# A change to a kernel

A Trainium2 kernel in raw Bass. Each change is traced through the code before it is run; then its result is given, and at the end why.

## The reference

~~~python
import jax, jax.numpy as jnp
from jax import lax
import numpy as np
D_MODEL = 1024
BATCH = 1
SEQ = 256
DEPTH = 2
N_MIXERS = 2
N_HEADS = 16
N_KV_HEADS = 4
HEAD_DIM = D_MODEL // N_HEADS
GROUP = N_HEADS // N_KV_HEADS
QKV_DIM = (N_HEADS + 2 * N_KV_HEADS) * HEAD_DIM
WINDOW = 128
BLOCK = 128
ROPE_THETA = 10000.0
CONV_WIDTH = 31
CONV_HALF = CONV_WIDTH // 2
D_FF = 3584
N_EXPERTS = 8
TOP_K = 2
LN_EPS = 1e-5
N_EVEN = (DEPTH + 1) // 2
N_ODD = DEPTH // 2
DN_ALPHA = (2 * DEPTH) ** 0.25
DN_BETA = (8 * DEPTH) ** -0.25
NEG_INF = -1e30
kernel_name = 'hybrid_swa_conformer_moe_deepnorm'
def layer_norm(x, g, b):
    xf = x.astype(jnp.float32)
    mu = jnp.mean(xf, axis=-1, keepdims=True)
    var = jnp.mean(jnp.square(xf - mu), axis=-1, keepdims=True)
    y = (xf - mu) * lax.rsqrt(var + LN_EPS) * g.astype(jnp.float32) + b.astype(jnp.float32)
    return y.astype(x.dtype)
def rope(t, cos, sin):
    tf = t.astype(jnp.float32)
    t1, t2 = jnp.split(tf, 2, axis=-1)
    rot = jnp.concatenate([-t2, t1], axis=-1)
    return (tf * cos[None, :, None, :] + rot * sin[None, :, None, :]).astype(t.dtype)
def windowed_gqa(x, w_qkv, sink, w_o):
    B, S, _ = x.shape
    nb = S // BLOCK
    qkv = x @ w_qkv
    q, k, v = jnp.split(qkv, [N_HEADS * HEAD_DIM, (N_HEADS + N_KV_HEADS) * HEAD_DIM], axis=-1)
    q = q.reshape(B, S, N_HEADS, HEAD_DIM)
    k = k.reshape(B, S, N_KV_HEADS, HEAD_DIM)
    v = v.reshape(B, S, N_KV_HEADS, HEAD_DIM)
    pos = jnp.arange(S, dtype=jnp.float32)
    inv_freq = ROPE_THETA ** (-jnp.arange(0, HEAD_DIM, 2, dtype=jnp.float32) / HEAD_DIM)
    ang = pos[:, None] * inv_freq[None, :]
    ang = jnp.concatenate([ang, ang], axis=-1)
    cos, sin = jnp.cos(ang), jnp.sin(ang)
    q = rope(q, cos, sin).reshape(B, nb, BLOCK, N_KV_HEADS, GROUP, HEAD_DIM)
    k = rope(k, cos, sin)
    def band(t):
        tp = jnp.pad(t, ((0, 0), (BLOCK, BLOCK), (0, 0), (0, 0)))
        tp = tp.reshape(B, nb + 2, BLOCK, N_KV_HEADS, HEAD_DIM)
        return jnp.concatenate([tp[:, :-2], tp[:, 1:-1], tp[:, 2:]], axis=2)
    kb, vb = band(k), band(v)
    s = jnp.einsum('bnqkgd,bnjkd->bnkgqj', q, kb).astype(jnp.float32) * (HEAD_DIM ** -0.5)
    blk = jnp.arange(nb)[:, None, None] * BLOCK
    qpos = blk + jnp.arange(BLOCK)[None, :, None]
    kpos = blk - BLOCK + jnp.arange(3 * BLOCK)[None, None, :]
    valid = (jnp.abs(kpos - qpos) <= WINDOW) & (kpos >= 0) & (kpos < S)
    s = jnp.where(valid[None, :, None, None], s, NEG_INF)
    sk = sink.astype(jnp.float32).reshape(N_KV_HEADS, GROUP)[None, None, :, :, None, None]
    m = jnp.maximum(jnp.max(s, axis=-1, keepdims=True), sk)
    p = jnp.exp(s - m)
    p = p / (jnp.sum(p, axis=-1, keepdims=True) + jnp.exp(sk - m))
    o = jnp.einsum('bnkgqj,bnjkd->bnqkgd', p.astype(vb.dtype), vb)
    return o.reshape(B, S, N_HEADS * HEAD_DIM) @ w_o
def conformer_conv(x, pw1_w, pw1_b, dw_w, dw_b, norm_g, norm_b, pw2_w, pw2_b):
    h = x @ pw1_w + pw1_b
    a, g = jnp.split(h, 2, axis=-1)
    h = a * jax.nn.sigmoid(g)
    h = lax.conv_general_dilated(
        h, dw_w[:, None, :].astype(h.dtype), window_strides=(1,),
        padding=[(CONV_HALF, CONV_HALF)],
        dimension_numbers=('NWC', 'WIO', 'NWC'),
        feature_group_count=D_MODEL) + dw_b
    h = jax.nn.silu(layer_norm(h, norm_g, norm_b))
    return h @ pw2_w + pw2_b
def swiglu(x, w_gate, w_up, w_down):
    return (jax.nn.silu(x @ w_gate) * (x @ w_up)) @ w_down
def moe_swiglu(x, router, w_gate, w_up, w_down):
    B, S, D = x.shape
    xt = x.reshape(B * S, D)
    logits = (xt @ router).astype(jnp.float32)
    top_v, top_i = lax.top_k(logits, TOP_K)
    gates = jax.nn.softmax(top_v, axis=-1)
    combine = jnp.sum(jax.nn.one_hot(top_i, N_EXPERTS, dtype=jnp.float32) * gates[..., None], axis=1)
    y = jnp.zeros((B * S, D), jnp.float32)
    for e in range(N_EXPERTS):
        y = y + combine[:, e:e + 1] * swiglu(xt, w_gate[e], w_up[e], w_down[e]).astype(jnp.float32)
    return y.astype(x.dtype).reshape(B, S, D)
def setup_inputs(seed: int = 0) -> dict:
    key = jax.random.key(seed)
    ks = jax.random.split(key, 24)
    f32 = jnp.float32
    def nrm(k, shape, scale):
        return jax.random.normal(k, shape, f32) * scale
    d_in = D_MODEL ** -0.5
    w_qk = nrm(ks[1], (N_EVEN, D_MODEL, (N_HEADS + N_KV_HEADS) * HEAD_DIM), d_in)
    w_v = nrm(ks[2], (N_EVEN, D_MODEL, N_KV_HEADS * HEAD_DIM), d_in * DN_BETA)
    return {
        'x': jax.random.normal(ks[0], (BATCH, SEQ, D_MODEL), f32),
        'attn_w_qkv': jnp.concatenate([w_qk, w_v], axis=-1),
        'attn_sink': nrm(ks[3], (N_EVEN, N_HEADS), 0.5),
        'attn_w_o': nrm(ks[4], (N_EVEN, N_HEADS * HEAD_DIM, D_MODEL), d_in * DN_BETA),
        'conv_pw1_w': nrm(ks[5], (N_ODD, D_MODEL, 2 * D_MODEL), d_in),
        'conv_pw1_b': nrm(ks[6], (N_ODD, 2 * D_MODEL), 0.02),
        'conv_dw_w': nrm(ks[7], (N_ODD, CONV_WIDTH, D_MODEL), CONV_WIDTH ** -0.5),
        'conv_dw_b': nrm(ks[8], (N_ODD, D_MODEL), 0.02),
        'conv_norm_g': 1.0 + nrm(ks[9], (N_ODD, D_MODEL), 0.02),
        'conv_norm_b': nrm(ks[10], (N_ODD, D_MODEL), 0.02),
        'conv_pw2_w': nrm(ks[11], (N_ODD, D_MODEL, D_MODEL), d_in * DN_BETA),
        'conv_pw2_b': nrm(ks[12], (N_ODD, D_MODEL), 0.02),
        'ffn_w_gate': nrm(ks[13], (N_EVEN, D_MODEL, D_FF), d_in),
        'ffn_w_up': nrm(ks[14], (N_EVEN, D_MODEL, D_FF), d_in),
        'ffn_w_down': nrm(ks[15], (N_EVEN, D_FF, D_MODEL), D_FF ** -0.5 * DN_BETA),
        'moe_router': nrm(ks[16], (N_ODD, D_MODEL, N_EXPERTS), d_in),
        'moe_w_gate': nrm(ks[17], (N_ODD, N_EXPERTS, D_MODEL, D_FF), d_in),
        'moe_w_up': nrm(ks[18], (N_ODD, N_EXPERTS, D_MODEL, D_FF), d_in),
        'moe_w_down': nrm(ks[19], (N_ODD, N_EXPERTS, D_FF, D_MODEL), D_FF ** -0.5 * DN_BETA),
        'ln_mix_g': 1.0 + nrm(ks[20], (DEPTH, D_MODEL), 0.02),
        'ln_mix_b': nrm(ks[21], (DEPTH, D_MODEL), 0.02),
        'ln_ffn_g': 1.0 + nrm(ks[22], (DEPTH, D_MODEL), 0.02),
        'ln_ffn_b': nrm(ks[23], (DEPTH, D_MODEL), 0.02),
    }
def reference(x, attn_w_qkv, attn_sink, attn_w_o, conv_pw1_w, conv_pw1_b, conv_dw_w, conv_dw_b,
              conv_norm_g, conv_norm_b, conv_pw2_w, conv_pw2_b, ffn_w_gate, ffn_w_up, ffn_w_down,
              moe_router, moe_w_gate, moe_w_up, moe_w_down, ln_mix_g, ln_mix_b, ln_ffn_g, ln_ffn_b):
    for i in range(DEPTH):
        j = i // N_MIXERS
        if i % N_MIXERS == 0:
            mix = windowed_gqa(x, attn_w_qkv[j], attn_sink[j], attn_w_o[j])
        else:
            mix = conformer_conv(x, conv_pw1_w[j], conv_pw1_b[j], conv_dw_w[j], conv_dw_b[j],
                                 conv_norm_g[j], conv_norm_b[j], conv_pw2_w[j], conv_pw2_b[j])
        x = layer_norm(DN_ALPHA * x + mix, ln_mix_g[i], ln_mix_b[i])
        if i % 2 == 0:
            ffn = swiglu(x, ffn_w_gate[j], ffn_w_up[j], ffn_w_down[j])
        else:
            ffn = moe_swiglu(x, moe_router[j], moe_w_gate[j], moe_w_up[j], moe_w_down[j])
        x = layer_norm(DN_ALPHA * x + ffn, ln_ffn_g[i], ln_ffn_b[i])
    return x
_drawn_inputs = setup_inputs
def setup_inputs(seed=0):
    import zlib
    import numpy as np
    out = dict(_drawn_inputs(seed))
    spreads = {}
    factors = {'attn_sink': 34.743,
     'conv_pw1_b': 8.0,
     'conv_dw_b': 6.663,
     'conv_norm_g': 8.0,
     'conv_norm_b': 22.55,
     'conv_pw2_b': 2.709}
    for name, (base, spread) in spreads.items():
        noise = np.random.default_rng([zlib.crc32(name.encode()), seed]).standard_normal(out[name].shape)
        drawn = base * np.exp(spread * noise) if base else spread * noise
        out[name] = __import__('jax').numpy.asarray(drawn.astype(out[name].dtype))
    for name, factor in factors.items():
        out[name] = (out[name] * factor).astype(out[name].dtype)
    return out
~~~

## The kernel

This version passes the check below. Parts that the changes do not touch are left out, as marked.

~~~python
from contextlib import ExitStack
import concourse.bass as bass
from concourse import mybir
import numpy as np
P = 128
D = 1024
T = 256
TT = T // P
KT = D // P
HEADS, KV, HD = 16, 4, 64
PAIRS = HEADS // 2
QT = PAIRS + KV // 2
TAPS, HALF_TAPS = 31, 15
FF = 3584
FB = FF // 512
EXPERTS = 8
BANK = 512
PANEL = 2048
RAW, SPLIT = 7, 3
# ... lines 20 to 26 stand in the diff
N_FFN = N_WO + 4
N_PW1 = N_FFN + PER_FFN
N_PW2 = N_PW1 + 8
N_MOE = N_PW2 + 4
# ... lines 31 to 36 left out
def build(nc, x, attn_w_qkv, attn_sink, attn_w_o, conv_pw1_w, conv_pw1_b, conv_dw_w, conv_dw_b,
# ... lines 38 to 44 left out
    def sb(name, shape, dt=fp32, where=ctx):
        return where.enter_context(nc.sbuf_tensor(name, shape, dt))
    def sem(name):
        return ctx.enter_context(nc.semaphore(name))
    with ctx:
# ... lines 50 to 63 left out
        psum = ctx.enter_context(nc.psum_tensor("psum", [P, 8, BANK], fp32))
# ... lines 65 to 87 left out
        hT_hi = sb("hT_hi", [P, TT, 4, P], f32r)
        hT_lo = sb("hT_lo", [P, TT, 4, P], f32r)
        conv = ExitStack()
        conv_rows = sb("conv_rows", [40, P], where=conv)
        tap_rows = sb("tap_rows", [32, D], where=conv)
        conv_cols = sb("conv_cols", [P, 40], where=conv)
        taps = sb("taps", [P, KT, 32], where=conv)
        sig = sb("sig", [P, 4, T], where=conv)
        glu = sb("glu", [P, KT, T + 2 * HALF_TAPS + 2], where=conv)
        cv = sb("cv", [P, KT, T], where=conv)
        cv_sq = sb("cv_sq", [P, KT, T], where=conv)
# ... lines 99 to 104 stand in the diff
        xg_hi = sb("xg_hi", [P, KT, T], f32r)
        xg_lo = sb("xg_lo", [P, KT, T], f32r)
        ye_hi = sb("ye_hi", [P, TT, D], f32r)
        ye_lo = sb("ye_lo", [P, TT, D], f32r)
        y_acc = sb("y_acc", [P, TT, D])
        router_x = y_acc[:, :, :].rearrange("p t d -> p (t d)").rearrange("p (k t) -> p k t", k=KT)
        pick = sb("pick", [P, TT, T], f32r)
        pickT = sb("pickT", [P, TT, T], f32r)
# ... lines 113 to 119 left out
        combine = sb("combine", [P, TT, EXPERTS + 1])
# ... lines 121 to 127 left out
        lo_ready = sem("lo_ready")
        panel_used = sem("panel_used")
# ... lines 130 to 140 left out
        tile_summed = sem("tile_summed")
# ... lines 142 to 148 left out
        pT_psum, pT_act, pT_dve = sem("pT_psum"), sem("pT_act"), sem("pT_dve")
        o_psum, o_hi, o_lo = sem("o_psum"), sem("o_hi"), sem("o_lo")
        silu_done, h_ready = sem("silu_done"), sem("h_ready")
        hT_psum, hT_hi_ready, hT_lo_ready = sem("hT_psum"), sem("hT_hi_ready"), sem("hT_lo_ready")
# ... lines 153 to 159 stand in the diff
        act_out, z_hi, z_lo = sem("act_out"), sem("z_hi"), sem("z_lo")
        x_scaled = sem("x_scaled")
        logits_psum, gate_arg_ready, gate_exp_ready = sem("logits_psum"), sem("gate_arg_ready"), sem("gate_exp_ready")
# ... lines 163 to 166 left out
        xg_psum, xg_hi_ready, xg_lo_ready = sem("xg_psum"), sem("xg_hi_ready"), sem("xg_lo_ready")
        ye_hi_ready, ye_lo_ready = sem("ye_hi_ready"), sem("ye_lo_ready")
        pickT_psum, pickT_ready = sem("pickT_psum"), sem("pickT_ready")
        scattered, y_added = sem("scattered"), sem("y_added")
# ... lines 171 to 190 left out
        def ffn_panels():
            for j in range(FB):
# ... lines 193 to 195 left out
                if j:
                    for half in range(2):
                        yield "down", j - 1, half
            for half in range(2):
                yield "down", FB - 1, half
        FFN_AT = {what: k for k, what in enumerate(ffn_panels())}
# ... lines 202 to 208 stand in the diff
            return ap.rearrange("p (h s d) -> p h s d", s=2, d=HD // 2)
        def rope_table(col, tt, n):
            t = consts[:, col + tt * 32:col + tt * 32 + 32]
            return t.unsqueeze(1).unsqueeze(1).broadcast_to([P, n, 2, 32]) if col == C_COS else \
                t.unsqueeze(1).broadcast_to([P, n, 32])
        block = ctx.enter_context(nc.Block())
        @block.sync
        def _(sp):
            def load(n0, e, dst_src):
                if n0 >= RAW:
                    sp.wait_ge(lo_ready, number(n0 - RAW + 1, e))
                for dst, src in dst_src:
                    sp.dma_start(dst, src).then_inc(landed[n0 % RAW], 16)
# ... lines 222 to 260 left out
        def _(pool):
# ... lines 262 to 269 left out
            for c in range(3):
                for tt in range(TT):
# ... lines 272 to 281 left out
                    nc.gpsimd.tensor_tensor(o, a, b, ALU.add).then_inc(rope_added, 1)
# ... lines 283 to 290 left out
            nc.gpsimd.memset(glu[:, :, :], 0.0).then_inc(pads_zero, 1)
            nc.gpsimd.memset(tap_rows[:, :], 0.0).then_inc(pads_zero, 1)
            nc.gpsimd.memset(mean_w[:, :], 1.0 / D).then_inc(pads_zero, 1)
            pool.wait_ge(pads_zero, 2)
            pool.dma_start(tap_rows[0:TAPS, :], conv_dw_w[0]).then_inc(conv_in, 16)
            for at, vec in ((0, conv_pw1_b), (16, conv_dw_b), (24, conv_norm_g), (32, conv_norm_b)):
                rows = vec.shape[1] // P
                pool.dma_start(conv_rows[at:at + rows, :], vec[0].rearrange("(r c) -> r c", c=P)).then_inc(conv_in, 16)
# ... lines 299 to 302 left out
            pool.wait_ge(xT_psum, 12)
            nc.gpsimd.tensor_scalar(X[:, :, :], X[:, :, :], ALPHA, None, ALU.mult).then_inc(x_scaled, 1)
            pool.wait_ge(x_scaled, 1)
# ... lines 306 to 311 stand in the diff
            load_norm(3, ln_ffn_g[1], ln_ffn_b[1])
            nc.gpsimd.memset(ye_hi[:, :, :].bitcast(fp32), 0.0).then_inc(ye_hi_ready, 1)
            nc.gpsimd.memset(ye_lo[:, :, :].bitcast(fp32), 0.0).then_inc(ye_lo_ready, 1)
            nc.gpsimd.memset(pickT[:, :, :].bitcast(fp32), 0.0).then_inc(pickT_ready, 1)
            nc.gpsimd.memset(slot[:, :, :], -1.0).then_inc(moe_zero, 1)
            nc.gpsimd.memset(combine[:, :, :], 0.0).then_inc(moe_zero, 1)
            pool.wait_ge(logits_psum, 1)
            nc.gpsimd.memset(y_acc[:, :, :], 0.0).then_inc(y_added, 1)
            root(3)
        @block.scalar
        def _(act):
            def round_panel(n0, e=None):
                act.wait_ge(landed[n0 % RAW], landed_at(n0, e))
                if n0 >= SPLIT:
                    act.wait_ge(panel_used, number(n0 - SPLIT + 1, e))
                nc.scalar.activation(w_hi[:, n0 % SPLIT, :], raw[:, n0 % RAW, :], ACT.Copy).then_inc(hi_ready, 1)
# ... lines 328 to 345 left out
            for s in range(PAIRS + 2):
# ... lines 347 to 362 left out
                if s >= 2:
                    j = s - 2
                    act.wait_ge(o_psum, j + 1)
                    nc.scalar.activation(xT_hi[:, j, :], bank(6 + j % 2, 0, T), ACT.Copy).then_inc(o_hi, 1)
# ... lines 367 to 369 left out
            def swiglu(first, e, nt, q0):
                def q(j):
                    return number_of(q0 + j, FB, e)
                def panel(kind, j, half):
                    if e is None and kind == "gate" and j == 0 and half == 0:
                        return
                    round_panel(first + FFN_AT[kind, j, half], e)
# ... lines 377 to 380 left out
                for j in range(FB):
# ... lines 382 to 388 left out
                    act.wait_ge(panel_used, number(first + FFN_AT["gate", j, 1] + 1, e))
                    if e is not None or j:
                        act.wait_ge(h_ready, q(j))
                    nc.scalar.activation(h_silu[:, 0:nt, :], psum[:, 0:nt, :], ACT.Silu).then_inc(silu_done, 1)
                    if e is not None and j == 1:
# ... lines 394 to 396 left out
                    if j:
                        panel("down", j - 1, 0)
                        panel("down", j - 1, 1)
# ... lines 400 to 409 stand in the diff
                    copy_gathered(e + 1, 3)
                    act.wait_ge(panel_used, number(first + PER_FFN, e))
                    nc.scalar.activation(ye_hi[:, 0:nt, :].rearrange("p s (k n) -> p (s k) n", k=2),
                                         psum[:, 4:4 + 2 * nt, :], ACT.Copy).then_inc(ye_hi_ready, 1)
            def copy_gathered(turn, i):
                act.wait_ge(xg_psum, turn * 4 + (i + 1))
                nc.scalar.activation(xg_hi[:, 2 * i:2 * i + 2, :].rearrange("p k t -> p (k t)"),
                                     bank(gather_bank(turn, i)),
                                     ACT.Copy).then_inc(xg_hi_ready, 1)
# ... lines 419 to 421 left out
            nc.scalar.activation(conv_cols[:, :], bank(0, 0, 40), ACT.Copy).then_inc(taps_ready, 1)
            nc.scalar.activation(taps[:, :, :].rearrange("p k t -> p (k t)"), bank(1, 0, KT * 32),
                                 ACT.Copy).then_inc(taps_ready, 1)
            round_panel(N_PW1 + 1)
            round_xT(2)
            act.wait_ge(taps_ready, 2)
            for n in range(N_PW1 + 2, N_PW1 + 8):
                round_panel(n)
                if n in (N_PW1 + 2, N_PW1 + 6):
                    c = (n - N_PW1) // 4
                    act.wait_ge(panel_used, n)
                    if c:
                        act.wait_ge(glu_done, 4)
                    for m in range(4):
                        col = 8 + 4 * c + m
                        nc.scalar.activation(sig[:, m, :], bank(4 + m, 0, T), ACT.Sigmoid,
                                             bias=conv_cols[:, col:col + 1]).then_inc(sig_done, 1)
            for t, m in enumerate(PE_TILES):
                def diagonal(i, tap, group):
# ... lines 441 to 443 left out
                    nc.scalar.activation(diag[:, i, :], ident, ACT.Copy, scale=tap).then_inc(diag_ready, 1)
# ... lines 445 to 449 left out
            for t, m in enumerate(PE_TILES):
                act.wait_ge(diag_used, 32 * (t + 1))
                nc.scalar.activation(cv[:, m, :], bank(t, 0, T), ACT.Identity,
                                     bias=conv_cols[:, 16 + m:17 + m]).then_inc(conv_act, 1)
# ... lines 454 to 489 left out
        def _(dve):
# ... lines 491 to 495 left out
            def rest_panel(n0, e=None):
                dve.wait_ge(hi_ready, number(n0 + 1, e))
                if n0 >= SPLIT:
                    dve.wait_ge(panel_used, number(n0 - SPLIT + 1, e))
                nc.vector.tensor_tensor(w_lo[:, n0 % SPLIT, :], raw[:, n0 % RAW, :],
                                        w_hi[:, n0 % SPLIT, :].bitcast(fp32), ALU.subtract).then_inc(lo_ready, 1)
# ... lines 502 to 534 left out
            for s in range(PAIRS + 3):
                if s < PAIRS:
# ... lines 537 to 548 left out
                    first = (2 * (s // 4)) * 4 + s % 4
# ... lines 550 to 581 left out
            def layer_norm(i, mix, alpha, wait_tile):
                halves = [slice(512 * k, 512 * k + 512) for k in range(2)]
                dve.wait_ge(gb_in, 32 * (i + 1))
                for tt in range(TT):
                    wait_tile(tt)
                    for k, s in enumerate(halves):
                        nc.vector.scalar_tensor_tensor(X[:, tt, s], X[:, tt, s], alpha, mix(tt, k),
                                                       ALU.mult, ALU.add).then_inc(dve_done, 1)
# ... lines 590 to 596 left out
                    nc.vector.tensor_scalar(var_eps[:, tt:tt + 1], mean_var[:, tt, 1:2], LN_EPS, None,
                                            ALU.add).then_inc(var_ready, 1)
                    for k, s in enumerate(halves):
                        nc.vector.scalar_tensor_tensor(X[:, tt, s], X[:, tt, s], mean_var[:, tt, 0:1],
                                                       ln_gb[:, 0, s], ALU.subtract, ALU.mult).then_inc(dve_done, 1)
                        steps[0] += 1
                    dve.wait_ge(rstd_ready, 2 * i + tt + 1)
                    for k, s in enumerate(halves):
                        dve.wait_ge(dve_done, steps[0] - 1 + k)
                        nc.vector.scalar_tensor_tensor(X[:, tt, s], X[:, tt, s], rstd[:, tt:tt + 1],
                                                       ln_gb[:, 1, s], ALU.mult, ALU.add).then_inc(x_ready, 1)
            def summed(i, panels):
                return lambda tt: dve.wait_ge(panel_used, panels) if tt else dve.wait_ge(tile_summed, i + 1)
            layer_norm(0, lambda tt, k: bank(2 * tt + k), ALPHA, summed(0, N_WO + 4))
            rest_xT(1)
            def swiglu(first, e, nt, q0):
                def q(j):
                    return number_of(q0 + j, FB, e)
                def panel(kind, j, half):
                    if e is None and kind == "gate" and j == 0 and half == 0:
                        return
                    rest_panel(first + FFN_AT[kind, j, half], e)
                def rest_hT(j):
                    dve.wait_ge(hT_hi_ready, q(j) + 1)
                    flat = lambda t: t[:, 0:nt].rearrange("p t k n -> p t (k n)")
                    nc.vector.tensor_tensor(flat(hT_lo), psum[:, 2:2 + nt, :], flat(hT_hi).bitcast(fp32),
                                            ALU.subtract).then_inc(hT_lo_ready, 1)
                for j in range(FB):
                    if j or e is None:
                        panel("gate", j, 0)
                        panel("gate", j, 1)
# ... lines 628 to 635 stand in the diff
                        one_hot(bass.ds(e + 1, 1))
                    if j:
                        panel("down", j - 1, 0)
                        panel("down", j - 1, 1)
                    dve.wait_ge(panel_used, number(first + FFN_AT["up", j, 1] + 1, e))
                    dve.wait_ge(silu_done, q(j) + 1)
                    if e is not None or j:
                        dve.wait_ge(hT_psum, q(j))
                    nc.vector.tensor_tensor(h[:, 0:nt, :], h_silu[:, 0:nt, :], psum[:, 2:2 + nt, :],
                                            ALU.mult).then_inc(h_ready, 1)
# ... lines 646 to 655 stand in the diff
                    copy_gathered(e + 1, 3)
                    dve.wait_ge(ye_hi_ready, e + 2)
                    rows = lambda t: t[:, 0:nt, :].rearrange("p s (k n) -> p (s k) n", k=2)
                    nc.vector.tensor_tensor(rows(ye_lo), psum[:, 4:4 + 2 * nt, :], rows(ye_hi).bitcast(fp32),
                                            ALU.subtract).then_inc(ye_lo_ready, 1)
            def copy_gathered(turn, i):
                dve.wait_ge(xg_psum, turn * 4 + (i + 1))
                nc.vector.tensor_copy(xg_lo[:, 2 * i:2 * i + 2, :].rearrange("p k t -> p (k t)"),
                                      bank(gather_bank(turn, i) + 1)).then_inc(xg_lo_ready, 1)
            def one_hot(e):
                for tt in range(TT):
# ... lines 667 to 686 stand in the diff
                dve.wait_ge(panel_used, N_PW1 + 4 * c + 4)
                for m in range(4):
                    col = 4 * c + m
                    dve.wait_ge(sig_done, col + 1)
                    nc.vector.scalar_tensor_tensor(glu[:, col, HALF_TAPS:HALF_TAPS + T], bank(m, 0, T),
                                                   conv_cols[:, col:col + 1], sig[:, m, :], ALU.add,
                                                   ALU.mult).then_inc(glu_done, 1)
            def convolve(tiles, done, first_tap, taps_end):
                if first_tap == 0:
                    for m in tiles:
                        nc.vector.tensor_scalar(cv[:, m, :], glu[:, m, 0:T], taps[:, m, 0:1],
                                                conv_cols[:, 16 + m:17 + m], ALU.mult, ALU.add).then_inc(conv_dve, 1)
                with dve.Fori(max(first_tap, 1), taps_end) as tap:
                    for i, m in enumerate(tiles):
                        dve.wait_ge(conv_dve, tap * len(tiles) + (done + i + 1 - len(tiles)))
                        nc.vector.scalar_tensor_tensor(cv[:, m, :], glu[:, m, bass.ds(tap, T)],
                                                       taps[:, m, bass.ds(tap, 1)], cv[:, m, :], ALU.mult,
                                                       ALU.add).then_inc(conv_dve, 1)
            for n in range(N_PW1 + 2, N_PW1 + 5):
                rest_panel(n)
# ... lines 707 to 721 stand in the diff
            for m in halves:
                nc.vector.tensor_tensor(cv[:, m, :], cv[:, m, :], by_token(4), ALU.subtract).then_inc(centred, 1)
            rest_panel(N_PW2)
            dve.wait_ge(cvar_psum, 1)
            nc.vector.tensor_scalar(cv_var[:, :], bank(5, 0, TT), LN_EPS, None, ALU.add).then_inc(cvar_ready, 1)
            dve.wait_ge(crstd_ready, 1)
            for tt in range(TT):
                nc.vector.tensor_scalar(diag[:, tt, :], ident, cv_rstd[:, tt:tt + 1], None,
                                        ALU.mult).then_inc(crstd_diag, 1)
            dve.wait_ge(crstd_psum, 1)
            for m in halves:
                nc.vector.tensor_tensor(cv[:, m, :], cv[:, m, :], by_token(6), ALU.mult).then_inc(scaled, 1)
            rest_panel(N_PW2 + 1)
            for i, m in enumerate(halves):
                dve.wait_ge(z_hi, i + 1)
                nc.vector.tensor_tensor(xT_lo[:, m, :], cv_sq[:, m, :], xT_hi[:, m, :].bitcast(fp32),
                                        ALU.subtract).then_inc(z_lo, 1)
# ... lines 739 to 766 left out
            nc.vector.memset(combine[:, :, 0:1], 0.0).then_inc(chosen_ready, 1)
# ... lines 768 to 785 left out
            rest_panel(N_MOE + 1)
# ... lines 787 to 789 left out
            with dve.Fori(0, EXPERTS) as e:
                both_tiles = dve.value_load(two_tiles[0:1, bass.ds(e, 1)], min_val=0, max_val=1)
                with dve.If(both_tiles > 0):
# ... lines 793 to 799 stand in the diff
        def _(pe):
            def three_passes(o, st, mv, start, stop):
                nc.tensor.matmul(o, st[0], mv[0], start=start, stop=False)
                nc.tensor.matmul(o, st[0], mv[1], start=False, stop=False)
                return nc.tensor.matmul(o, st[1], mv[0], start=False, stop=stop)
            def both(hi, lo, *at):
                return hi[at], lo[at]
            def panel(n0, a, b):
                return w_hi[:, n0 % SPLIT, a:b], w_lo[:, n0 % SPLIT, a:b]
            def wide_panel(n0, e, half, banks, lhs):
                pe.wait_ge(lo_ready, number(n0 + 1, e))
                for tt, b in enumerate(banks):
                    for kk in range(4):
# ... lines 813 to 829 stand in the diff
            def transpose_x(r):
                def put(kt, tt):
                    at = (kt % 2) * T + tt * P
                    return nc.tensor.transpose(bank(XT_BANK[r] + kt // 2, at, at + P), X[:, tt, kt * P:kt * P + P],
# ... lines 834 to 858 left out
            for b in range(QT // 2):
                for j in (2 * b, 2 * b + 1):
                    for tt in range(TT):
                        at = (j % 2) * T + tt * P
# ... lines 863 to 866 left out
            for s in range(PAIRS + 3):
# ... lines 868 to 877 left out
                if 2 <= s < PAIRS + 2:
# ... lines 879 to 883 left out
                    for b in range(2):
                        for kt in range(TT):
                            for qb in range(TT):
                                at = kt * T + qb * P
# ... lines 888 to 890 left out
                if s >= 3:
# ... lines 892 to 896 left out
                    for kt in range(TT):
                        for b in range(2):
                            kv = 2 * (j // 4) + b
                            last = nc.tensor.matmul(psum[HD * b:HD * b + HD, 6 + j % 2, 0:T],
                                                    v[:, kt, kv * HD:kv * HD + HD], pT[:, j % 2, b, kt, :],
                                                    start=kt == 0, stop=kt == 1)
# ... lines 903 to 921 stand in the diff
                    if e is not None or j:
                        pe.wait_ge(silu_done, q(j))
# ... lines 924 to 932 stand in the diff
                                                           pick[:, tt, st * P:st * P + P].bitcast(fp32), ident)
                        last.then_inc(pickT_psum, 1)
                    if e is not None or j:
                        pe.wait_ge(hT_lo_ready, q(j))
                    for half in range(2):
# ... lines 938 to 943 stand in the diff
                            pe.wait_ge(silu_done, q(j) + 1)
                            gather(e + 1, 0)
                        down(j - 1, 1)
                    if e is not None and j == 0:
# ... lines 948 to 950 left out
                    pe.wait_ge(h_ready, q(j) + 1)
                    for tt in range(nt):
                        for kk in range(4):
# ... lines 954 to 967 stand in the diff
                elif i:
                    pe.wait_ge(xg_hi_ready, turn * 4 + i)
                    pe.wait_ge(xg_lo_ready, turn * 4 + i)
                else:
                    pe.wait_ge(pick_ready, turn + 1)
                for b, part in enumerate((xT_hi, xT_lo)):
                    rows = part[:, :, :].rearrange("p k t -> p (k t)")
                    for kk in range(2):
                        for tt in range(TT):
                            at = tt * D + (2 * i + kk) * P
                            last = nc.tensor.matmul(bank(gather_bank(turn, i) + b, kk * T, kk * T + T),
                                                    rows[:, at:at + P], pick[:, tt, :],
                                                    start=tt == 0, stop=tt == 1)
                last.then_inc(xg_psum, 1)
            def scatter():
                for tt in range(TT):
# ... lines 984 to 989 left out
                    last.then_inc(scattered, 1)
# ... lines 991 to 998 left out
            pe.wait_ge(taps_ready, 2)
            transpose_x(2)
            for i in range(4):
                banks = range(4, 8) if i % 2 == 0 else range(0, 4)
                if i == 2:
                    pe.wait_ge(sig_done, 4)
                if i == 3:
                    pe.wait_ge(glu_done, 4)
                for half in range(2):
                    wait_xT(2, half)
                    n0 = N_PW1 + 2 * i + half
                    pe.wait_ge(lo_ready, n0 + 1)
                    for m, b in enumerate(banks):
                        for kk in range(4):
                            at = 512 * kk + P * m
# ... lines 1014 to 1017 left out
                    last.then_inc(panel_used, 1)
            pe.wait_ge(sig_done, 8)
            pe.wait_ge(glu_done, 8)
            for t, m in enumerate(PE_TILES):
                for i in range(TAP_GROUP):
                    pe.wait_ge(diag_ready, 32 * t + i + 1)
                    nc.tensor.matmul(bank(t, 0, T), diag[:, i, :], glu[:, m, i:i + T], start=i == 0,
                                     stop=False, skip_group_check=True).then_inc(diag_used, 1)
                with pe.Fori(1, 32 // TAP_GROUP) as group:
                    for i in range(TAP_GROUP):
                        pe.wait_ge(diag_ready, group * TAP_GROUP + (32 * t + i + 1))
                        last = nc.tensor.matmul(bank(t, 0, T), diag[:, i, :],
# ... lines 1030 to 1053 stand in the diff
            pe.wait_ge(rx_act, 2)
            pe.wait_ge(rx_dve, 2)
            for tt in range(TT):
                for kt in range(KT):
                    last = nc.tensor.matmul(bank(tt, 0, EXPERTS), router_x[:, kt, tt * P:tt * P + P], router[:, kt, :],
                                            start=kt == 0, stop=kt == KT - 1)
# ... lines 1060 to 1065 left out
            nc.tensor.matmul(bank(4, 0, EXPERTS), ones, chosen[:, 1, :], start=False, stop=True).then_inc(slot_psum, 1)
            pe.wait_ge(routed, 1)
            def g_cols(kt, tt):
                at = (slice(None), kt, slice(tt * P, tt * P + P))
                return xg_hi[at], xg_lo[at]
            pe.wait_ge(x_hi_ready, 1)
            pe.wait_ge(x_lo_ready, 1)
            for i in range(4):
# ... lines 1074 to 1081 stand in the diff
                    swiglu(N_MOE, e, 1, FB, g_cols)
            pe.wait_ge(ye_lo_ready, EXPERTS + 1)
            pe.wait_ge(pickT_ready, EXPERTS + 1)
            scatter()
# ... lines 1086 to 1100 left out
    for tt in range(TT):
# ... lines 1102 to 1122 left out
~~~

## The check

Each version is built for the chip and then run in the instruction-level simulator with its race detector on. The run must end, and the outputs must be finite and agree with the reference within bounds. A version can fail by a data race, a semaphore race, a deadlock, NaN or inf, wrong values, a read of memory that it has not written, or a refusal by the build. The simulator fills memory that was never written with NaN and refuses most reads of bytes that still belong to an earlier tile. The race detector takes semaphore waits and drains, with what follows from them, as order. Queue order serves between TensorE's matmuls and transposes, except in the row-tile case below; on another engine it does not order a compute instruction's write after an earlier compute instruction's read, whatever the distance. It also counts as data races, when nothing orders them, two engines on one PSUM bank and 32-partition quadrant, reads included; two matmuls from different row tiles of one tiling mode into one bank and quadrant; and two Pool instructions in which different Q7 cores both read or both write the same 16 partitions, the cores being counted from each operand's start partition. A wait on an engine's compute instruction covers its earlier compute instructions. Most reads of SBUF or PSUM bytes last written under another tensor's name are refused, padding included.

## Change 1, to the kernel above

~~~diff
--- before.py
+++ after.py
@@ -20,7 +20,7 @@
 PER_FFN = 6 * FB
 LN_EPS = 1e-5
 ALPHA = 4.0 ** 0.25
-DVE_TILES, PE_TILES = (0, 1, 2, 3, 4), (5, 6, 7)
+DVE_EARLY, DVE_LATE, POOL_TILE, PE_TILES = (0, 1, 2), (4,), 3, (5, 6, 7)
 TAP_GROUP = 4
 N_QKV = 0
 N_WO = N_QKV + 6
@@ -99,6 +99,7 @@
         cv_var = sb("cv_var", [P, TT], where=conv)
         cv_rstd = sb("cv_rstd", [P, TT], where=conv)
         diag = sb("diag", [P, TAP_GROUP, P], where=conv)
+        pool_term = sb("pool_term", [P, T], where=conv)
         pw2_b = sb("pw2_b", [P, D], where=conv)
         mean_w = sb("mean_w", [P, P], where=conv)
         conv.close()
@@ -153,7 +154,8 @@
         pads_zero, conv_colsT, taps_ready = sem("pads_zero"), sem("conv_colsT"), sem("taps_ready")
         sig_done, glu_done = sem("sig_done"), sem("glu_done")
         diag_ready, diag_used = sem("diag_ready"), sem("diag_used")
-        conv_act, conv_dve = sem("conv_act"), sem("conv_dve")
+        conv_act, conv_dve, conv_pool = sem("conv_act"), sem("conv_dve"), sem("conv_pool")
+        pool_term_ready = sem("pool_term_ready")
         mean_psum, centred, squared, cvar_psum = sem("mean_psum"), sem("centred"), sem("squared"), sem("cvar_psum")
         cvar_ready, crstd_ready, scaled = sem("cvar_ready"), sem("crstd_ready"), sem("scaled")
         crstd_diag, crstd_psum = sem("crstd_diag"), sem("crstd_psum")
@@ -202,7 +204,7 @@
         G_B, U_B, Y_B = (0, 1), (2, 3), ((4, 5), (6, 7))
         XT_BANK = (4, 4, 0, 4)
         def gather_bank(turn, i):
-            return 2 * i if isinstance(turn, int) else 0
+            return 2 * i if isinstance(turn, int) else (0, 0, 2, 2)[i]
         def bank(i, a=0, b=BANK):
             return psum[:, i, a:b]
         def heads_view(ap):
@@ -306,6 +308,18 @@
             pool.wait_ge(conv_in, 96)
             for tt in range(TT):
                 nc.gpsimd.tensor_tensor(X[:, tt, :], X[:, tt, :], pw2_b[:, :], ALU.add).then_inc(x_scaled, 1)
+            m = POOL_TILE
+            pool.wait_ge(taps_ready, 2)
+            pool.wait_ge(glu_done, 4)
+            nc.gpsimd.tensor_scalar(cv[:, m, :], glu[:, m, 0:T], taps[:, m, 0:1], conv_cols[:, 16 + m:17 + m],
+                                    ALU.mult, ALU.add).then_inc(conv_pool, 1)
+            with pool.Fori(1, TAPS) as tap:
+                pool.wait_ge(conv_pool, tap)
+                nc.gpsimd.tensor_tensor(pool_term[:, :], glu[:, m, bass.ds(tap, T)],
+                                        taps[:, m, bass.ds(tap, 1)].broadcast_to([P, T]),
+                                        ALU.mult).then_inc(pool_term_ready, 1)
+                pool.wait_ge(pool_term_ready, tap)
+                nc.gpsimd.tensor_tensor(cv[:, m, :], cv[:, m, :], pool_term[:, :], ALU.add).then_inc(conv_pool, 1)
             pool.wait_ge(cvar_ready, 1)
             nc.gpsimd.tensor_tensor(cv_rstd[:, :], cv_var[:, :], minus_half[:, :], ALU.pow).then_inc(crstd_ready, 1)
             root(2)
@@ -400,10 +414,11 @@
                 if e is not None:
                     copy_gathered(e + 1, 0)
                 panel("down", FB - 1, 0)
-                panel("down", FB - 1, 1)
                 round_hT(FB - 1)
                 if e is not None:
                     copy_gathered(e + 1, 1)
+                panel("down", FB - 1, 1)
+                if e is not None:
                     round_panel(first + PER_FFN, e)
                     copy_gathered(e + 1, 2)
                     round_panel(first + PER_FFN + 1, e)
@@ -628,8 +643,10 @@
                     if j:
                         rest_hT(j - 1)
                     if e is not None and j == 1:
-                        add_scattered(e)
+                        add_scattered(e, 0)
                     panel("up", j, 0)
+                    if e is not None and j == 1:
+                        add_scattered(e, 1)
                     panel("up", j, 1)
                     if e is not None and j == 2:
                         dve.wait_ge(pickT_psum, e + 1)
@@ -646,10 +663,11 @@
                 if e is not None:
                     copy_gathered(e + 1, 0)
                 panel("down", FB - 1, 0)
-                panel("down", FB - 1, 1)
                 rest_hT(FB - 1)
                 if e is not None:
                     copy_gathered(e + 1, 1)
+                panel("down", FB - 1, 1)
+                if e is not None:
                     rest_panel(first + PER_FFN, e)
                     copy_gathered(e + 1, 2)
                     rest_panel(first + PER_FFN + 1, e)
@@ -667,20 +685,19 @@
                     last = nc.vector.tensor_scalar(pick[:, tt, :], consts[:, C_IOTA:C_IOTA + T], slot[:, tt, e], None,
                                                    ALU.is_equal)
                 last.then_inc(pick_ready, 1)
-            def add_scattered(e):
-                for tt in range(TT):
-                    dve.wait_ge(scattered, e * 2 + (tt + 1))
-                    for k in range(2):
-                        s = slice(512 * k, 512 * k + 512)
-                        gate = combine[:, tt, e:e + 1] if e is EXPERTS else combine[:, tt, bass.ds(e, 1)]
-                        dve.wait_ge(y_added, e * 4 + 1)
-                        nc.vector.scalar_tensor_tensor(y_acc[:, tt, s], bank(4 + 2 * tt + k), gate, y_acc[:, tt, s],
-                                                       ALU.mult, ALU.add).then_inc(y_added, 1)
+            def add_scattered(e, tt):
+                dve.wait_ge(scattered, e * 2 + (tt + 1))
+                for k in range(2):
+                    s = slice(512 * k, 512 * k + 512)
+                    gate = combine[:, tt, e:e + 1] if e is EXPERTS else combine[:, tt, bass.ds(e, 1)]
+                    dve.wait_ge(y_added, e * 4 + 1)
+                    nc.vector.scalar_tensor_tensor(y_acc[:, tt, s], bank(4 + 2 * tt + k), gate, y_acc[:, tt, s],
+                                                   ALU.mult, ALU.add).then_inc(y_added, 1)
             swiglu(N_FFN, None, TT, 0)
             rest_panel(N_PW1)
-            rest_panel(N_PW1 + 1)
             layer_norm(1, lambda tt, k: bank(4 + 2 * tt + k), ALPHA, summed(1, N_FFN + PER_FFN))
             rest_xT(2)
+            rest_panel(N_PW1 + 1)
             dve.wait_ge(taps_ready, 2)
             dve.wait_ge(pads_zero, 3)
             def gated(c):
@@ -707,15 +724,14 @@
             gated(0)
             rest_panel(N_PW1 + 5)
             rest_panel(N_PW1 + 6)
-            early = DVE_TILES[:4]
             dve.wait_ge(glu_done, 4)
-            convolve(early, 0, 0, 4)
+            convolve(DVE_EARLY, 0, 0, 4)
             rest_panel(N_PW1 + 7)
-            convolve(early, 0, 4, 10)
+            convolve(DVE_EARLY, 0, 4, 10)
             gated(1)
-            convolve(early, 0, 10, TAPS)
+            convolve(DVE_EARLY, 0, 10, TAPS)
             dve.wait_ge(glu_done, 8)
-            convolve(DVE_TILES[4:], 4 * TAPS, 0, TAPS)
+            convolve(DVE_LATE, TAPS * len(DVE_EARLY), 0, TAPS)
             by_token = lambda b: bank(b, 0, T).unsqueeze(1).broadcast_to([P, KT // 2, T])
             halves = [slice(4 * i, 4 * i + 4) for i in range(2)]
             dve.wait_ge(mean_psum, 1)
@@ -793,7 +809,8 @@
                     swiglu(N_MOE, e, TT, FB)
                 with dve.Else():
                     swiglu(N_MOE, e, 1, FB)
-            add_scattered(EXPERTS)
+            for tt in range(TT):
+                add_scattered(EXPERTS, tt)
             layer_norm(3, lambda tt, k: y_acc[:, tt, 512 * k:512 * k + 512], ALPHA,
                        lambda tt: dve.wait_ge(y_added, 4 * EXPERTS + 2 * tt + 3))
         @block.tensor
@@ -813,17 +830,28 @@
                         last = three_passes(bank(b), lhs(4 * half + kk, tt), panel(n0, 512 * kk, 512 * kk + 512),
                                             half == 0 and kk == 0, half == 1 and kk == 3)
                 return last.then_inc(panel_used, 1)
-            def tall_panel(n0, e, banks, lhs, start, stop):
+            def tall_tile(n0, tt, pair, lhs, start, stop):
+                for kk in range(2):
+                    for k, b in enumerate(pair):
+                        at = D * kk + 512 * k
+                        last = three_passes(bank(b), lhs(kk, tt), panel(n0, at, at + 512),
+                                            start and kk == 0, stop and kk == 1)
+                return last
+            def tall_panel(n0, e, banks, lhs, start, stop=False):
                 pe.wait_ge(lo_ready, number(n0 + 1, e))
                 for tt, pair in enumerate(banks):
-                    for kk in range(2):
-                        for k, b in enumerate(pair):
-                            at = D * kk + 512 * k
-                            last = three_passes(bank(b), lhs(kk, tt), panel(n0, at, at + 512),
-                                                start and kk == 0, stop and kk == 1)
-                    if e is None and stop and tt == 0:
-                        last.then_inc(tile_summed, 1)
+                    last = tall_tile(n0, tt, pair, lhs, start, stop)
                 return last.then_inc(panel_used, 1)
+            def last_tall_panels(n0, banks, lhs0, lhs1):
+                for tt, pair in enumerate(banks):
+                    if tt == 0:
+                        pe.wait_ge(lo_ready, n0 + 1)
+                    first = tall_tile(n0, tt, pair, lhs0, False, False)
+                    if tt == 0:
+                        pe.wait_ge(lo_ready, n0 + 2)
+                        tall_tile(n0 + 1, tt, pair, lhs1, False, True).then_inc(tile_summed, 1)
+                first.then_inc(panel_used, 1)
+                tall_tile(n0 + 1, tt, pair, lhs1, False, True).then_inc(panel_used, 1)
             def x_cols(kt, tt):
                 at = (slice(None), kt, slice(tt * P, tt * P + P))
                 return xT_hi[at], xT_lo[at]
@@ -903,19 +931,21 @@
                     last.then_inc(o_psum, 1)
             pe.wait_ge(o_lo, PAIRS)
             pe.wait_ge(masked, 2 * PAIRS)
-            for i in range(4):
-                tall_panel(N_WO + i, None, ((0, 1), (2, 3)), lambda kk, tt: x_cols(2 * i + kk, tt), i == 0, i == 3)
+            x_tiles = [lambda kk, tt, i=i: x_cols(2 * i + kk, tt) for i in range(4)]
+            for i in range(2):
+                tall_panel(N_WO + i, None, ((0, 1), (2, 3)), x_tiles[i], i == 0)
+            last_tall_panels(N_WO + 2, ((0, 1), (2, 3)), x_tiles[2], x_tiles[3])
             transpose_x(1)
             def swiglu(first, e, nt, q0, lhs):
                 gb, ub, yb = G_B[:nt], U_B[:nt], Y_B[:nt]
                 def q(j):
                     return number_of(q0 + j, FB, e)
+                def hidden(half):
+                    return lambda kk, tt: (hT_hi[:, tt, 2 * half + kk, :], hT_lo[:, tt, 2 * half + kk, :])
                 def down(j, half):
                     if half == 0:
                         pe.wait_ge(hT_lo_ready, q(j) + 1)
-                    def hidden(kk, tt):
-                        return hT_hi[:, tt, 2 * half + kk, :], hT_lo[:, tt, 2 * half + kk, :]
-                    tall_panel(first + FFN_AT["down", j, half], e, yb, hidden, j == 0 and half == 0,
+                    tall_panel(first + FFN_AT["down", j, half], e, yb, hidden(half), j == 0 and half == 0,
                                j == FB - 1 and half == 1)
                 for j in range(FB):
                     last_block = e is not None and j == FB - 1
@@ -924,9 +954,12 @@
                     for half in range(2):
                         if e is None and j == 0:
                             wait_xT(1, half)
+                        elif e is not None and j == 0:
+                            pe.wait_ge(xg_hi_ready, e * 4 + (2 + 2 * half))
+                            pe.wait_ge(xg_lo_ready, e * 4 + (2 + 2 * half))
                         wide_panel(first + FFN_AT["gate", j, half], e, half, gb, lhs)
                     if e is not None and j == 1:
-                        pe.wait_ge(y_added, e * 4 + 5)
+                        pe.wait_ge(y_added, e * 4 + 3)
                         for st in range(TT):
                             for tt in range(TT):
                                 last = nc.tensor.transpose(bank(4, st * T + tt * P, st * T + tt * P + P),
@@ -938,6 +971,7 @@
                         wide_panel(first + FFN_AT["up", j, half], e, half, ub, lhs)
                     if e is not None and j == 1:
                         pe.wait_ge(pickT_ready, e + 2)
+                        pe.wait_ge(y_added, e * 4 + 5)
                     if j:
                         down(j - 1, 0)
                         if last_block:
@@ -954,14 +988,15 @@
                             last = nc.tensor.transpose(bank(ub[tt], kk * P, kk * P + P), h[:, tt, kk * P:kk * P + P],
                                                        ident)
                     last.then_inc(hT_psum, 1)
-                if e is not None:
-                    gather(e + 1, 1)
+                if e is None:
+                    pe.wait_ge(hT_lo_ready, FB)
+                    last_tall_panels(first + PER_FFN - 2, yb, hidden(0), hidden(1))
+                    return
+                gather(e + 1, 1)
                 down(FB - 1, 0)
-                if e is not None:
-                    gather(e + 1, 2)
+                gather(e + 1, 2)
                 down(FB - 1, 1)
-                if e is not None:
-                    gather(e + 1, 3)
+                gather(e + 1, 3)
             def gather(turn, i):
                 if isinstance(turn, int):
                     pe.wait_ge(pick_ready, 1)
@@ -1030,24 +1065,32 @@
                                                 glu[:, m, bass.ds(group * TAP_GROUP + i, T)], start=False,
                                                 stop=False, skip_group_check=True)
                         last.then_inc(diag_used, 1)
-            pe.wait_ge(conv_dve, TAPS * len(DVE_TILES))
-            pe.wait_ge(conv_act, len(PE_TILES))
-            for m in range(KT):
-                last = nc.tensor.matmul(bank(4, 0, T), mean_w[:, :], cv[:, m, :], start=m == 0, stop=m == KT - 1)
+            tiles = DVE_EARLY + (POOL_TILE,) + PE_TILES + DVE_LATE
+            for k, m in enumerate(tiles):
+                if m in PE_TILES:
+                    pe.wait_ge(conv_act, PE_TILES.index(m) + 1)
+                elif m == POOL_TILE:
+                    pe.wait_ge(conv_pool, TAPS)
+                else:
+                    pe.wait_ge(conv_dve, TAPS * (len(DVE_EARLY) if m in DVE_EARLY else len(DVE_EARLY + DVE_LATE)))
+                last = nc.tensor.matmul(bank(4, 0, T), mean_w[:, :], cv[:, m, :], start=k == 0, stop=k == KT - 1)
             last.then_inc(mean_psum, 1)
-            pe.wait_ge(squared, 2)
-            for tt in range(TT):
-                for m in range(KT):
-                    last = nc.tensor.matmul(bank(5, tt, tt + 1), cv_sq[:, m, tt * P:tt * P + P], mean_w[:, 0:1],
-                                            start=m == 0, stop=m == KT - 1)
+            for i in range(2):
+                pe.wait_ge(squared, i + 1)
+                for tt in range(TT):
+                    for m in range(4 * i, 4 * i + 4):
+                        last = nc.tensor.matmul(bank(5, tt, tt + 1), cv_sq[:, m, tt * P:tt * P + P], mean_w[:, 0:1],
+                                                start=m == 0, stop=m == KT - 1, skip_group_check=True)
             last.then_inc(cvar_psum, 1)
             pe.wait_ge(crstd_diag, 2)
             for tt in range(TT):
                 last = nc.tensor.matmul(bank(6, tt * P, tt * P + P), ones, diag[:, tt, :], start=True, stop=True)
             last.then_inc(crstd_psum, 1)
-            for i in range(4):
-                pe.wait_ge(z_lo, 1 + i // 2)
-                tall_panel(N_PW2 + i, None, ((0, 1), (2, 3)), lambda kk, tt: x_cols(2 * i + kk, tt), i == 0, i == 3)
+            pe.wait_ge(z_lo, 1)
+            for i in range(2):
+                tall_panel(N_PW2 + i, None, ((0, 1), (2, 3)), x_tiles[i], i == 0)
+            pe.wait_ge(z_lo, 2)
+            last_tall_panels(N_PW2 + 2, ((0, 1), (2, 3)), x_tiles[2], x_tiles[3])
             pe.wait_ge(scaled, 2)
             transpose_x(3)
             pe.wait_ge(router_in, 16)
@@ -1074,8 +1117,6 @@
                 gather(0, i)
             with pe.Fori(0, EXPERTS) as e:
                 both_tiles = pe.value_load(two_tiles[0:1, bass.ds(e, 1)], min_val=0, max_val=1)
-                pe.wait_ge(xg_hi_ready, e * 4 + 4)
-                pe.wait_ge(xg_lo_ready, e * 4 + 4)
                 with pe.If(both_tiles > 0):
                     swiglu(N_MOE, e, TT, FB, g_cols)
                 with pe.Else():
~~~

### Trace

1. Hunks, in order.
- Tile split: `DVE_EARLY=(0,1,2)`, `DVE_LATE=(4,)`, `POOL_TILE=3`, PE tiles 5 to 7.
- `pool_term` [P,256] is added inside the aliased conv region.
- Semaphores `conv_pool` and `pool_term_ready` are added.
- `gather_bank` in the loop becomes 0,0,2,2.
- Pool convolves tile 3 of `cv`.
- ACT and DVE: the last down panel moves after the `hT` split and `copy_gathered(…,1)`.
- DVE: `add_scattered` is split per `tt`, and `rest_panel(N_PW1 + 1)` moves after the layer norm.
- PE: `last_tall_panels` replaces the final two panels in three dense places.
- PE swiglu: finer `xg` waits, and `y_added` waits of +3 then +5.
- PE: mean matmuls are reordered with per-tile waits. Variance matmuls in bank 5 are split into two halves with `skip_group_check=True`.
- PE: the top-of-loop `xg` waits are removed.

2. Does the split still cover all tiles? 0,1,2 | 3 | 4 | 5,6,7 makes eight, and `tiles` in the mean lists each once. `start=k == 0` and `stop=k == KT - 1` follow position, so the mean group in bank 4 is well formed.

3. `pool_term` shifts `pw2_b` and `mean_w` by 1024 bytes. Offsets in the region: `conv_rows` ends at 512, `tap_rows` 4608, `conv_cols` 4768, `taps` 5792, `sig` 9888, `glu` 19104, `cv` 27296, `cv_sq` 35488, the two small ones 35528, `diag` 37600, `pool_term` 38624, `pw2_b` 42720, `mean_w` 43232. Assuming the overlay starts at the same place, `xg` and `ye` take 32768, `y_acc` runs to 40960, `pick` to 43008 and `pickT` follows. So `mean_w` now overlaps the start of `pickT`, which Pool memsets. That memset follows `pool.wait_ge(cvar_ready, 1)`. DVE raises `cvar_ready` after `cvar_psum`, which the last reader of `mean_w` raises. Ordered. The region does not outgrow the MoE tensors.

4. Pool convolution. `glu_done >= 4` means columns 0 to 3 of `gated(0)` are written, tile 3 included. The first op raises `conv_pool` to 1. Tap 1 waits for 1, writes `pool_term`, waits `pool_term_ready >= 1`, adds, giving 2. Tap 15 waits for 15: the add of tap 14 has read `pool_term`, so rewriting it is safe. Tap 30 ends at 31, and PE waits for `TAPS` = 31. Operands are all SBUF and start at partition 0, so each Q7 core stays on its own partitions. The reads of `glu` reach column 30+255=285, inside 288. Legal, ordered and counted correctly.

5. DVE convolution counts. Early: tap 1, i=0 waits 3+(0+0+1-3)=1; tap 30, i=2 waits 90+0=90, which is tap 29 of tile 2. It ends at 93. Late: done=93, tap 1 waits 1+93=94, the initial op; it ends at 124. PE waits 93 for tiles 0 to 2 and 124 for tile 4. Exact. DVE later rewrites Pool's `cv[:, 3]` only after `mean_psum`, which follows `conv_pool`.

6. `last_tall_panels`. At tt=0: panel n0, wait, panel n0+1 with `tile_summed`; at tt=1: n0 raises `panel_used`, then n0+1 raises it again. Does splitting n0+1 need an early release? Rounding n0+1 needs `panel_used >= n0-1`, that is panels up to n0-2, all released. No cycle. DVE at `rest_panel(N_PW1)` needs `N_PW1-2`, released before the pair. `summed` waits `tile_summed` for tt=0 and all panels for tt=1. Banks are disjoint. Groups start in the earlier calls; the dense FFN's start is in `down(0, 0)`. `x_tiles` binds `i=i`.

7. MoE gathers. Gather 1 reuses banks 0,1 after waiting xg ready at turn*4+1; gather 2 uses 2,3 after +2, and `down(FB - 1, 0)` has already waited for `hT_lo_ready`, so the `hT` transposes there are read. Gather 3 waits for +3. ACT order is copy0, down0, hT, copy1, down1, extra panel, copy2, extra panel, copy3. The down1 panel needs only down(5,0) used; the second extra panel needs down(6,0) used, which PE reaches after gather 1 and before gather 2. No cycle.

8. Gate waits: half 0 needs e*4+2, tiles 0 to 3 of `xg`, and banks 0,1 have been read. Half 1 needs e*4+4, before the up projection writes banks 2,3. For turn 0, gather 0 is in banks 0,1 and gather 1 in 2,3, also covered.

9. `y_added` starts at 1 from Pool. After `add_scattered(e, 0)` it is e*4+3: banks 4,5 are read, so the pick transposes in bank 4 are safe. `down(0, …)` writes banks 4 to 7 after e*4+5. DVE's second part lies after up panel 0, which needs only gate(1,0) used, already issued before PE's wait. No deadlock.

10. Variance matmuls. What happens in bank 5 when the two columns' groups interleave? All outputs are `bank(5, tt, tt + 1)` over 128 partitions.
- i=0, tt=0: m=0 has start=True, column 0 written and its bit set; m=1,2,3 accumulate. Column 0 = S0(0..3).
- i=0, tt=1: m=0 has `start=m == 0` True. The Trainium skill's PSUM page says such a matmul clears the written bits of the whole 2 KiB bank on each quadrant it touches, leaving the data. Column 0's bit is now clear. Column 1 gathers S1(0..3).
- i=1, tt=0: m=4 has start=False. Column 0's bit is clear, so it overwrites S0(0..3), then m=5,6,7 add. Column 0 = S0(4..7).
- i=1, tt=1: column 1's bit is set by its own matmuls, and nothing has a start, so it ends as the full sum.
The old code finished tt=0 over all m before tt=1 started, so the clearing was harmless there. `skip_group_check=True` takes the group check away and does not alter the bits.

11. Is the loss visible? `cv_var` for tokens 0 to 127 keeps about half of the variance, so `cv_rstd` is about 1.4 times too large. This scales the normalised conv values before `conv_norm_g` (scaled by 8), the shift, SiLU and the second pointwise product. SiLU and the added bias make it no pure scale, and the residual is added afterwards, so the next layer norm does not cancel it; expert choices may change too. Column 0 stays finite and positive, so no NaN arises.

12. Are the split waits themselves raced? `squared >= 1` presumably covers tiles 0 to 3; the ACT lines that raise it are left out. The reads of `cv_sq` and bank 5 meet no other engine before `cvar_psum`.

13. Weighing: Pool's chain, the shifted buffers, bank reuse and panel waits all hold from the printed lines. One fault is certain on every schedule: the second `start` in bank 5 discards half of the variance of the first token tile. The forecast is a run that ends, with finite outputs that disagree with the reference.

Verdict before the run: it gives wrong values (chance of passing: 3 in 100).

### Result

The version gave wrong values.

~~~text
output 0 (1, 256, 1024): relative error 9.457e-02 (under 2e-2 is asked for); farthest at (0, 21, 999): 1.4399302005767822 for 0.6649158000946045
~~~

## Trying a fix

Step 10 found it: `start=m == 0` fires again for column 1 of bank 5 and token tile 0 loses tiles 0 to 3 of its variance. The message's farthest point, (0, 21, 999), is token 21, in that tile; 9.457e-02 exceeds 2e-2. One start per bank is needed.

~~~diff
--- before.py
+++ after.py
@@ -1081,5 +1081,5 @@
                     for m in range(4 * i, 4 * i + 4):
                         last = nc.tensor.matmul(bank(5, tt, tt + 1), cv_sq[:, m, tt * P:tt * P + P], mean_w[:, 0:1],
-                                                start=m == 0, stop=m == KT - 1, skip_group_check=True)
+                                            start=m == 0 and tt == 0, stop=m == KT - 1, skip_group_check=True)
             last.then_inc(cvar_psum, 1)
             pe.wait_ge(crstd_diag, 2)
~~~

The only start in bank 5 is now its first matmul, which clears the bits of the whole bank. Column 1's first matmul finds its bit clear and overwrites; all later ones add, so both columns hold eight tiles. The split at `squared` stays, and no wait or count moves. Two risks remain: a build rule against a group without a start, and a second fault hidden by the wrong values. Both look small against the traced orderings. Chance of passing: 90 in 100.

The patched version passed the check.

The run confirms the one-start patch in the simulator; the patched version was not run on a chip. The patch cures the fault: column 1 no longer clears column 0's bit. It moves no wait and gives up no part of the change. `skip_group_check=True` stays, so the group check remains off for these matmuls. The printed lines show no other place with this slip. No run tested the other hunks alone.

## Why change 1 failed

The rule is the one on the Trainium skill's PSUM page: a starting matmul clears the written bits of its whole bank on each quadrant it touches, so groups with disjoint columns still share one clearing. Before the change `for tt` stood outside `for m in range(KT)`, and each sum was complete before the next start, so two starts in bank 5 did no harm. "One start per bank is needed" in the fix is therefore stricter than the rule: a start must not come while another group in that bank and quadrant still has matmuls to add. That page measured the clearing on trn2, so a chip would also give wrong numbers, without an error; not run there.

The trace in hindsight. Steps 10 and 11 decided it and hold.

Step 9 is likely false in "which needs only gate(1,0) used". If the left-out lines order the panels gate, up, down, `up` of block 1, half 0 is panel 6, and SPLIT = 3 makes it wait for panel 3, which is `up` of block 0, half 1. PE uses that panel earlier still, so the absence of a deadlock stands.

Step 3 assumed the overlay's common start, and step 12 presumed the left-out lines that raise `squared`. The patched version keeps the Pool convolution, `last_tall_panels` and the split waits and passes, which settles those doubts for the simulator only. Step 13 claims too much in "all hold from the printed lines": the shifted buffers rest on the assumed start, and the panel wait of step 9 on the left-out panel order.

To carry over. When a change leaves two accumulation groups open in one PSUM bank and quadrant, follow the written bits through each `start`, even where the columns are disjoint. Treat a newly added `skip_group_check=True` as a reason to do that by hand.
